# A change to a kernel

A Trainium2 kernel in Tile. Each change is traced through the code before it is run; then its result is given, and at the end why.

## The inputs

From the reference program:

~~~python
D_MODEL = 1024
BATCH = 1
SEQ = 512
DEPTH = 1
GRID_W = 64
CTX_LEN = 256
DN_HEADS = 4
DN_DK = 128
DN_DV = 128
DN_QK = DN_HEADS * DN_DK
DN_WIDTH = DN_HEADS * DN_DV
DN_CONV_DIM = 2 * DN_QK + DN_WIDTH
SHORT_CONV = 7
CHUNK = 64
CF_CH = 512
CF_K = 31
D_MIX = DN_WIDTH + CF_CH
OFF_Z = DN_CONV_DIM
OFF_BA = OFF_Z + DN_WIDTH
OFF_CF = OFF_BA + 4 * DN_HEADS
D_IN = OFF_CF + 2 * CF_CH
N_EXPERTS = 64
TOP_K = 6
N_GROUPS = 8
TOPK_GROUPS = 4
D_EXPERT = 256
D_SHARED = 256
ROUTED_SCALE = 2.5
MOE_BLOCK = 128
EPS = 1e-6
DEPTH_2 = 2
HEAD_DIM = 64
D_MIX_2 = D_MODEL
N_GH = 4
GROUP_W = N_GH * HEAD_DIM
IDX_HEADS = 8
IDX_DIM = 64
TOPK_MAX = 256
RET_THETA = 10000.0
GLA_DK = HEAD_DIM // 2
GLA_RANK = 16
GLA_TAU = 16.0
DIFF_DK = HEAD_DIM // 2
ROPE_THETA = 500000.0
ROPE_FRAC = 4
D_FF = 4 * D_MODEL
Q_BLOCK = 128
NEG_INF = -1e30
IN_COLS = sum(IN_SPLITS)
_drawn_inputs = setup_inputs
def setup_inputs(seed=0):
    out = dict(first_inputs(seed))
    for name, value in second_inputs(seed + 1).items():
        if name != "x":
            out[name + "_2"] = value
    return out
def setup_inputs(seed=0):
    import zlib
    import numpy as np
    out = dict(_drawn_inputs(seed))
    spreads = {}
    factors = {'c_ctx': 3.892,
     'dn_norm_g': 2.672,
     'cf_ln_g': 2.974,
     'cf_ln_b': 3.465,
     'attn_pre_g_2': 2.794,
     'attn_post_g_2': 5.723,
     'mlp_pre_g_2': 5.631,
     'mlp_post_g_2': 5.83,
     'gla_ba_2': 5.307,
     'lam_q1_2': 5.341,
     'lam_k1_2': 4.022,
     'lam_q2_2': 8.0,
     'lam_k2_2': 6.051,
     'head_norm_g_2': 5.362}
    for name, (base, spread) in spreads.items():
        noise = np.random.default_rng([zlib.crc32(name.encode()), seed]).standard_normal(out[name].shape)
        drawn = base * np.exp(spread * noise) if base else spread * noise
        out[name] = jnp.asarray(drawn.astype(out[name].dtype))
    for name, factor in factors.items():
        out[name] = (out[name] * factor).astype(out[name].dtype)
    return out
~~~

## The kernel

This version passes the check below. Parts that the changes do not touch are left out, as marked.

~~~python
import math
from contextlib import ExitStack
import numpy as np
import concourse.bass as bass
import concourse.tile as tile
from concourse import mybir
F32 = mybir.dt.float32
F32R = mybir.dt.float32r
BF = mybir.dt.bfloat16
I32 = mybir.dt.int32
U32 = mybir.dt.uint32
AF = mybir.ActivationFunctionType
OP = mybir.AluOpType
# ... lines 14 to 16 left out
P = 128
T = 512
NT = 4
D = 1024
# ... lines 21 to 23 left out
NE = 64
CAP = 128
BIG = 1.0e6
# ... lines 27 to 32 left out
FIRST = 2
TWICE = (2, 3)
# ... lines 35 to 37 left out
RINGB = 1
# ... lines 39 to 41 left out
CAPS = (128, 128, 96, 80, 72, 64, 56, 48, 48, 40, 40, 32, 32, 24, 24, 16)
# ... lines 43 to 45 left out
def _consts():
    c = {}
    r = np.arange(P)
    ch, pos = r // 64, r % 64
    same = ch[:, None] == ch[None, :]
# ... lines 51 to 129 left out
    at = np.cumsum((0,) + cuts)
# ... lines 131 to 171 left out
class Kern:
    def __init__(self, tc, ins, outs):
        self.tc, self.nc, self.I, self.O = tc, tc.nc, ins, outs
# ... lines 175 to 179 left out
        self.behind, self.held = [], []
    def pool(self, name, bufs=1, space=None, es=None, side=None):
# ... lines 182 to 195 left out
        return self.psum.tile(list(shape), dt, tag=tag, name="ps_" + tag, bufs=self.banks[tag])
# ... lines 197 to 202 left out
        self.psum = self.pool("psum", space=PSUM, es=self.pses)
# ... lines 204 to 217 left out
        self.at = {}
# ... lines 219 to 232 left out
    def C(self, name):
        return self.at[name]
# ... lines 235 to 250 left out
    def split(self, hi, lo, src, eng=None):
# ... lines 252 to 254 left out
        raw = (pool or self.ring).tile([P, KD * RING_W], F32, tag="raw", name="raw")
# ... lines 256 to 273 left out
    def mm3(self, out, wh, wl, xh, xl, first, last):
        mm = self.nc.tensor.matmul
        i = mm(out, wh, xh, start=first, stop=False)
        if self.behind:
            self.tc.add_manual_dep(self.behind.pop().ins, i.ins.name, mybir.DependencyInfo(mybir.DependencyClass.NoSync, mybir.DependencyReason.DATA), reason="order")
# ... lines 279 to 300 left out
        nc.vector.tensor_scalar(b, v.bitcast(I32), 1, None, op0=OP.logical_shift_right)
# ... lines 302 to 321 left out
    def on_rows(self, pool, col):
        dst = pool.tile([P, D], F32, name="cb")
# ... lines 324 to 329 left out
    def first_mods(self, es, a1, a2, ct):
# ... lines 331 to 333 left out
        scr = [self.hl.tile([P, D], F32, tag="wl", name="mdt") for _ in range(2)]
# ... lines 335 to 340 left out
        for j, raw in zip(range(8), raws):
# ... lines 342 to 366 left out
    def stats(self, x, n, pool, tag):
# ... lines 368 to 382 left out
        nc.vector.tensor_scalar(v, p, 1.0 / D, EPS, op0=OP.mult, op1=OP.add)
# ... lines 384 to 387 left out
    def mod_tile(self, k, x, A, B, rb, dst, n, pool, tp=None):
# ... lines 389 to 412 left out
    def block1_mix(self):
        nc, I = self.nc, self.I
# ... lines 415 to 426 left out
        self.ring = self.pool("ring", bufs=2, es=esr, side="right")
# ... lines 428 to 455 left out
        def chunk(c0, n, cuts=(P, P)):
            v = self.load_w(w_in, c0, n)
            o, parts = 0, []
            for m in cuts:
                wh, wl = (self.hl.tile([P, KD * P], F32R, tag=x, name=x)[:, :KD * m].rearrange("p (k n) -> p k n", k=KD) for x in ("wh", "wl"))
                self.split(wh, wl, v[:, :, o:o + m], nc.gpsimd)
                parts.append((wh, wl))
# ... lines 463 to 465 left out
        def mods(pool, n=2):
            i = done[0]
            done[0] += n
            raw = pool.tile([P, n * D], F32, tag="raw" if n == 2 else "rawm", name="rawm", bufs=1 if n == 1 else None)
            nc.sync.dma_start(raw, I["w_mod"][:, D * (16 + i):D * (16 + i + n)])
# ... lines 471 to 479 left out
        for act, nt, dst in ((hc, 2, self.bac), (hx, 4, self.bax)):
# ... lines 481 to 497 left out
        for p in range(2):
            R = self.preps([(Sc, t, d, self.kcc, self.vcc, None, (work[0][d], pair[0][d]), "c0%d" % d) for d, t in ((0, p), (1, 1 - p))])
# ... lines 500 to 513 left out
        for j in range(2):
            for mm, w in enumerate(chunk(2064 + j * 256, 256)):
                nc.scalar.copy(self.cfy[:, 2 * j + mm], tile_p(w, 0))
            mods(self.ring)
            for _ in range(3):
                mods(rm, 1)
        for j in range(2):
# ... lines 521 to 524 left out
            mods(self.ring)
            for _ in range(3):
                mods(rm, 1)
        for j in range(2):
            for mm, w in enumerate(chunk(1536 + j * 256, 256)):
                nc.scalar.activation(self.zs[:, 2 * j + mm], tile_p(w, 0), AF.Silu)
            mods(self.ring)
            for _ in range(3):
# ... lines 533 to 535 left out
        work.append(self.delta_work(1, esr, "right"))
# ... lines 537 to 542 left out
        R = {}
        hd = [[[], []] for _ in range(2)]
        for zs in ((0, 1), (2, 3)):
            got = self.preps([(Sx, t, d, self.kc, self.vcm, self.qc, (work[z % 2][d], pair[z if z < 2 else 2 * (z - 2)][d]), "c%d%d" % (z % 2, d))
                              for z in zs for d, t in ((0, z), (1, 3 - z))])
            R.update({z: got[2 * j:2 * j + 2] for j, z in enumerate(zs)})
# ... lines 549 to 575 left out
            ps = [self.ps(tag=n) for n in ("c00", "c01", "c10", "c11")]
# ... lines 577 to 591 left out
    def delta_scalars(self, pool, nt, ba, kc, qc, tag, work):
        nc = self.nc
        t_ = lambda n, *shp, dt=F32: pool.tile([P] + list(shp), dt, name=tag + n)
        bav = ba.rearrange("p t (d x h) -> p t d x h", d=2, x=2)
        zz = t_("zz", nt, 2, 2, 4)
# ... lines 597 to 601 left out
        e, u, l, w = (t_(k, n) for k in ("e", "u", "l", "w"))
# ... lines 603 to 614 left out
        sp = l.rearrange("p (t d x h) -> p t d x h", t=nt, d=2, x=2)
        lnb, g = t_("lnb", nt, 8), t_("g", nt, 8)
        for d in range(2):
            c = slice(d * 4, d * 4 + 4)
            nc.vector.tensor_scalar(lnb[:, :, c], sp[:, :, d, 0], -1.0, None, op0=OP.mult)
            nc.vector.tensor_mul(g[:, :, c], sp[:, :, d, 1], bcm(self.nega[:, c], nt))
        def lnr(src, m):
            p = self.ps((P, nt, 4))
            for h in range(4):
                sq = work.tile([P, 4, P], F32, tag="vb" if h % 2 else "kb", name="sq").rearrange("p b c -> p (b c)")[:, :nt * P]
                nc.scalar.activation(sq, src[:, h], AF.Square)
                for t in range(nt):
                    nc.tensor.matmul(p[:, t, h:h + 1], sq[:, t * P:(t + 1) * P], self.ones1, start=True, stop=True)
            o = t_(m, nt, 4)
# ... lines 629 to 635 left out
        for t in range(nt):
            for d in range(2):
                c = slice(d * 4, d * 4 + 4)
                nc.tensor.matmul(gp[:, 0, t, c], self.C("tri%d" % d), g[:, t, c], start=True, stop=True)
            nc.tensor.matmul(gp[:, 1, t, :], self.C("same"), g[:, t, :], start=True, stop=True)
            for i in range(2):
                nc.tensor.matmul(gl[:, i, t, :], self.C("half%d" % i), g[:, t, :], start=True, stop=True)
        gc, gt = t_("gc", nt, 8), t_("gt", nt, 8)
        nc.vector.tensor_copy(gc, gp[:, 0])
        nc.vector.tensor_sub(gt, gp[:, 1], gc)
        r["gle"] = t_("gle", 2, nt, 8)
        nc.scalar.activation(r["gle"], gl, AF.Exp)
        lk8, nb, rb, sw, sk = (t_(k, nt, 8) for k in ("lk8", "nb", "rb", "sw", "sk"))
# ... lines 649 to 655 left out
        sb = t_("sb", nt, 8)
# ... lines 657 to 660 left out
        if qc is not None:
            lq = lnr(qc, "lq")
            rq = t_("rq", nt, 8)
# ... lines 664 to 669 left out
    def prep(self, S, t, d, kc, vc, qc, pools, stream):
# ... lines 671 to 678 left out
        e4 = bcm(self.C("estack"), 4)
        mm = nc.tensor.matmul
        def decays(key, mask, tag=None):
# ... lines 682 to 684 left out
            mm(p, self.C("same"), f(e), start=True, stop=False)
# ... lines 686 to 712 left out
        R = {}
# ... lines 714 to 736 left out
        off = lambda dst, name: diag(dst, lambda o, hs: nc.gpsimd.tensor_mul(o, n[hs], bcm(self.C(name)[hs], 4)))
        n4 = w_("n4", "erow")
        nc.gpsimd.tensor_mul(n4, n, bcm(self.C("b4"), 4))
# ... lines 740 to 743 left out
        for _ in range(2):
# ... lines 745 to 764 left out
        R["w"] = dp.tile([P, 4, P], F32, tag="wt", name="wt")
# ... lines 766 to 769 left out
    def preps(self, args):
        gens = [self.prep(*a) for a in args]
        out = [next(g) for g in gens]
        for g in gens:
            for _ in g:
                pass
        return out
    def step(self, S, R, st, d, t, i, first, last, o=None, o_first=False):
# ... lines 778 to 811 left out
    def delta_work(self, i, es, side=None):
        out = []
        for d in range(2):
# ... lines 815 to 818 left out
            out.append((dw, L))
# ... lines 820 to 822 left out
    def delta_consts(self, db):
# ... lines 824 to 831 left out
        for m, n in ((self.mstrict, "mstrict"), (self.mincl, "mincl")):
            for d in range(2):
                nc.gpsimd.tensor_copy(m[:, d], bcm(self.C(n)[:, d * 64:d * 64 + 64], 4))
        f = lambda a: a.rearrange("p d h i -> p d (h i)")
        self.mstrict, self.mincl = f(self.mstrict), f(self.mincl)
    def conformer(self, pool):
        nc = self.nc
        ys = []
        for t in range(4):
            src = self.cfy[:, t]
            y = pool.tile([P, T], F32, tag="cfc%d" % t, name="cfc")
            w = lambda j: self.V("cf_dw_w", (15 + j) * 4 + t)
            nc.vector.tensor_scalar(y, src, w(0), self.V("cf_dw_b", t), op0=OP.mult, op1=OP.add)
            for j in range(1, 8):
                m = T - 64 * j
                nc.vector.scalar_tensor_tensor(y[:, :m], src[:, 64 * j:], w(j), y[:, :m], op0=OP.mult, op1=OP.add)
                nc.vector.scalar_tensor_tensor(y[:, 64 * j:], src[:, :m], w(-j), y[:, 64 * j:], op0=OP.mult, op1=OP.add)
            ys.append(y)
# ... lines 850 to 904 left out
    def rms(self, xk, pool, n=KD, d=D, tag="rm", w=T):
# ... lines 906 to 909 left out
    def route(self, logits, R):
        nc, I = self.nc, self.I
# ... lines 912 to 922 left out
        nc.vector.tensor_reduce(m1, g(sel), axis=AX.X, op=OP.max)
        nc.vector.tensor_tensor(g(a), g(sel), bcl(m1, E8), op=OP.is_equal)
        nc.vector.tensor_reduce(c, g(a), axis=AX.X, op=OP.add)
        nc.vector.scalar_tensor_tensor(f(b), f(a), NEG, f(sel), op0=OP.mult, op1=OP.add)
        nc.vector.tensor_reduce(m2, g(b), axis=AX.X, op=OP.max)
# ... lines 928 to 939 left out
        nc.vector.tensor_mul(fx(y), fx(y), bcm(self.C("lower8"), NT))
        nc.vector.tensor_add(x, x, y)
        k = t3("rk", NT, G)
        nc.vector.tensor_reduce(k, x, axis=AX.X, op=OP.add)
# ... lines 944 to 954 left out
        W = sc
        nc.vector.tensor_mul(W, sc, S)
        ws = t3("rws", NT)
        nc.vector.tensor_reduce(ws, W, axis=AX.X, op=OP.add)
        nc.vector.reciprocal(ws, ws)
        nc.vector.tensor_scalar(ws, ws, 2.5, None, op0=OP.mult)
        nc.vector.tensor_mul(W, W, bcl(ws, NE))
# ... lines 962 to 967 left out
        pos, x4, y4 = b, fx(x), fx(y)
        nc.vector.scalar_tensor_tensor(pos, pp, 1.0, S, op0=OP.add, op1=OP.mult)
        nc.vector.tensor_scalar(pos, pos, -1.0, None, op0=OP.add)
        cp = self.ps((P, NE), tag="y")
        for t in range(NT):
            nc.tensor.matmul(cp, self.onesb, Sb[:, t], start=t == 0, stop=t == NT - 1)
# ... lines 974 to 976 left out
        c64 = lambda n: self.C(n)[:NE, :NE]
        cnt, keyc = t3("rcnt", 1)[:NE], t3("rkeyc", 1)[:NE]
        key, more, same, perm = (x4[:NE, q] for q in range(4))
        nc.vector.tensor_copy(cnt, cc[:NE, 0:1])
        nc.vector.tensor_add(key, cp[:NE], self.C("bias")[:NE])
        nc.vector.tensor_add(keyc, cnt, self.C("biasc")[:NE])
        nc.vector.tensor_scalar(same, key, keyc, None, op0=OP.is_equal)
        nc.vector.tensor_scalar(more, key, keyc, None, op0=OP.is_lt)
        nc.vector.tensor_mul(same, same, c64("before"))
# ... lines 986 to 989 left out
        cp = self.ps((P, 3, NE), tag="y")
        nc.tensor.matmul(cp[:, 0], self.C("pidx")[:NE].to_broadcast([NE, P]), perm, start=True, stop=True)
        nc.tensor.matmul(cp[:, 1], cnt.to_broadcast([NE, P]), perm, start=True, stop=True)
        nc.vector.tensor_copy(R["eid"], cp[:, 0])
        nc.vector.tensor_copy(R["eidi"], cp[0:1, 0])
        cc = self.ps((P, 8), tag="y")
        nc.tensor.matmul(cc[:NE, 0:1], perm, cnt, start=True, stop=True)
        for src, dst in ((pos, R["pos"]), (W, R["W"])):
            p = self.ps((P, NT, P), tag="tp")
            for t in range(NT):
                nc.tensor.transpose(p[:NE, t], src[:, t], self.ident)
# ... lines 1001 to 1006 left out
        def blocks(dst, cnt, cap, tmp):
            nc.vector.tensor_tensor(dst, cnt, cap, op=OP.is_gt)
            for q in range(1, -(-(T - CAPS[-1]) // CAP)):
                nc.vector.scalar_tensor_tensor(tmp, cap, float(CAP * q), cnt, op0=OP.add, op1=OP.is_lt)
                nc.vector.tensor_add(dst, dst, tmp)
        nb, tmp, nbc, cr = y4[:, 0], y4[:, 1], t3("rnbc", 1), t3("rcx", 1)
        blocks(nb, cp[:, 1], self.C("caps"), tmp)
        nc.vector.tensor_copy(cr[:NE], cc[:NE, 0:1])
        blocks(nbc[:NE], cr[:NE], self.C("capc")[:NE], tmp[:NE, 0:1])
        nc.tensor.matmul(cp[:, 2], nbc[:NE].to_broadcast([NE, P]), c64("before"), start=True, stop=True)
        nc.vector.tensor_copy(R["start"], cp[:, 2])
        nc.vector.tensor_add(R["end"], R["start"], nb)
        nc.vector.tensor_reduce(R["nov"], nb, axis=AX.X, op=OP.add)
        aux = R["aux"]
        nc.gpsimd.tensor_copy(aux[:, :, :, 0], self.C("pidx").unsqueeze(2).to_broadcast([P, NT, NE]))
        for t in range(NT):
            nc.gpsimd.memset(aux[:, t, :, 1], float(t))
        nc.gpsimd.memset(aux[:, :, :, 2], 1.0)
        self.parts(aux[:, :, :, 3:6], R["W"], a)
        es.close()
    def parts(self, dst, W, tmp):
        nc = self.nc
        d = lambda q: dst[:, :, :, q] if len(dst.shape) == 4 else dst[:, :, q]
        nc.vector.tensor_copy(d(0), W)
        nc.vector.tensor_sub(tmp, W, d(0))
        nc.vector.tensor_copy(d(1), tmp)
        nc.vector.tensor_sub(tmp, tmp, d(1))
        nc.vector.tensor_copy(d(2), tmp)
    def slots(self, pos, aux, n, cap, pool, tag, bufs):
        nc = self.nc
        p = self.ps((P, n, 6), tag="sl")
        for j in range(n):
            oh = pool.tile([P, NT, CAP], BF, tag="oneh", name="oneh", bufs=3)[:, :, :cap]
            nc.vector.tensor_tensor(oh, bcm(self.C("iota128")[:, :cap], NT), bcl(pos(j), cap), op=OP.is_equal)
# ... lines 1041 to 1058 stand in the diff
            if isinstance(ring, list):
                ring.append(ring.pop(0))
            raw = (ring[-1] if isinstance(ring, list) else ring).tile([P, KD * RING_W], F32, tag="raw", name="raw")
            self.loaded = (eng or self.nc.sync).dma_start(raw[:, :2048], w[:, 2048 * i:2048 * i + 2048])
            out.append(raw[:, :2048].rearrange("p (k n) -> p k n", k=k))
        return out[1:] + out[:1]
    def gather(self, src):
        xg = self.xgs[self.nxg % len(self.xgs)][:src.shape[0]]
        self.nxg += 1
# ... lines 1068 to 1074 stand in the diff
        wg, wu, wd = W
        lo, hi = slice(0, cap), slice(64, 64 + cap)
        xT = pool.tile([P, KD, CAP], F32, tag="xT", name="xT", bufs=2)[:, :, :cap]
        for j in range(2):
            p = self.ps((P, 4, cap), tag="tp")
            for k in range(4):
                nc.tensor.transpose(p[:, k], xg[:, (4 * j + k) * P:(4 * j + k + 1) * P], self.ident[:cap, :cap])
            nc.scalar.copy(xT[:, 4 * j:4 * j + 4], p)
        yield
        pair = cap <= 64
# ... lines 1085 to 1095 left out
        h = pool.tile([CAP, 256], F32, tag="eh", name="eh", bufs=2)[:cap]
        nc.scalar.activation(h, gate, AF.Silu)
        nc.vector.scalar_tensor_tensor(h, h, wt, up, op0=OP.mult, op1=OP.mult)
        yield
        hT = pool.tile([P, 2, CAP], F32, tag="ehT", name="ehT", bufs=2)[:, :, :cap]
        p = self.ps((P, 2, cap), tag="tp")
        for k in range(2):
            nc.tensor.transpose(p[:, k], h[:, k * P:(k + 1) * P], self.ident[:cap, :cap])
        nc.vector.tensor_copy(hT, p)
        yield
        y = pool.tile([CAP, D], F32, tag="ey", name="ey", bufs=2)[:cap]
        ps = [self.ps(tag="y")] * 2 if pair else [self.ps(tag="y") for _ in range(2)]
        os_ = [ps[0][lo], ps[1][hi if pair else lo]]
        for k in range(2) if pair else ():
            for n, o in enumerate(os_):
                mm(o, hT[:, k], wd[:, k, n * T:(n + 1) * T], start=k == 0, stop=k == 1)
        for n, o in enumerate(os_):
# ... lines 1113 to 1120 stand in the diff
        cp = self.pool("moec", es=es)
        self.consts("moe", cp, nc.gpsimd)
        self.trib = cp.tile([P, P], BF, name="trib")
# ... lines 1124 to 1131 stand in the diff
        self.alias = {"tp": ["c00", "c01"], "gu": ["c10", "c11"], "y": ["ax", "st0", "st1"], "sl": ["dn"]}
        ahead = self.pool("ringA", bufs=6, es=es)
        sp = self.sp = self.pool("slots", es=es)
        es1 = self.es1
        self.subs = (nc.gpsimd,)
        self.esh.close()
        h = self.h2
        b = self.pool("moe1", es=es1, side="right")
        self.hlM = self.pool("hlM", bufs=1, es=es1, side="right")
        R["aux"] = cp.tile([P, NT, NE, 6], BF, name="Raux")
        self.xgs = [cp.tile([CAP, D], F32, name="xg%d" % i) for i in range(4)]
# ... lines 1143 to 1151 stand in the diff
        nc.scalar.copy(lt, self.mtile(self.rw, 0, h, m=NE))
        lg = self.ps((P, NT, NE))
        for t in range(NT):
            nc.tensor.transpose(lg[:, t], lt[:, t * P:(t + 1) * P], self.ident[:NE, :NE])
# ... lines 1156 to 1168 stand in the diff
            due.setdefault(max(0, at - 6), []).append(g)
        def sl(e, n, b=0):
            pos = R["pos"][:, :, e:e + n]
            if b:
                q = sp.tile([P, NT, n], F32, name="pos2")
# ... lines 1174 to 1182 stand in the diff
        for g in due.pop(0, ()):
            sl(*g)
        for i in range(3):
            start(i)
        esb = ExitStack()
        ring = [self.pool("ringB", bufs=RINGB, es=esb)] * RINGB + [ahead] * 6
        self.hl, self.nhl = [self.hlM, self.hlS, self.hlS, self.hlM], 0
        for j in range(2):
# ... lines 1191 to 1197 stand in the diff
            g = b.tile([P, T], F32, tag="sg_", name="sg_", bufs=2)
            nc.scalar.activation(g, self.mtile(self.wgu[0, m], 0, h), AF.Silu)
            nc.vector.tensor_mul(g, g, self.mtile(self.wgu[1, m], 0, h))
            self.split(s_h[0][:, m], s_h[1][:, m], g)
        for m in range(KD):
            p = self.ps(tag="gu" if m % 2 else "y")
            for k in range(2):
                c = slice(m % 4 * P, m % 4 * P + P)
                self.mm3(p, wd[m // 4][0][:, k, c], wd[m // 4][1][:, k, c], s_h[0][:, k], s_h[1][:, k], k == 0, k == 1)
            nc.vector.scalar_tensor_tensor(self.x[:, m], p, self.gt2[:, m:m + 1], self.x[:, m], op0=OP.mult, op1=OP.add)
        es1.close()
        b2 = self.pool("moe2", es=esb)
        ring += [self.pool("ringD", bufs=RINGD, es=esb)] * RINGD
        ov = cp.tile([P, 1], F32, name="ov")
        left = cp.tile([P, 1], I32, name="left")
        def begin(i):
# ... lines 1214 to 1220 stand in the diff
        self.sc_2 = self.cst.tile([P, KD], F32, name="sc_2")
        nc.scalar.activation(self.sc_2, self.V("c_2", 0, KD), AF.Silu)
        self.pend = self.mods(0, range(0, MODS_B * 256, 256), [ring] * MODS_B)
        begin(0)
        for i in range(n + 1):
            for g in due.pop(i, ()):
                sl(*g)
            if i + 3 < n:
                start(i + 3)
            if i == 48:
                self.cb = self.on_rows(b2, lambda k: self.sc_2[:, k:k + 1])
            if i >= 50 and i % 4 == 0:
                self.pend.pop(0)()
            if i + 1 < n:
                begin(i + 1)
            if i:
                next(runs[i - 1])
            if i < n:
                next(runs[i])
            if i:
                for _ in runs[i - 1]:
                    pass
        for f in self.pend:
            f()
        nc.vector.tensor_copy(left, R["nov"])
# ... lines 1246 to 1253 stand in the diff
        esb.close()
        es.close()
    def moe_ahead(self):
        es = self.es1 = ExitStack()
        self.ring = self.pool("ringW", bufs=2, es=es, side="right")
        self.hlS = self.pool("hlS", bufs=2, es=es, side="right")
        self.mr = self.pool("moer", es=es, side="right")
        self.sqa = self.mr.tile([P, T], F32, name="sqa")
# ... lines 1262 to 1268 stand in the diff
        self.esh = ExitStack()
        self.mhw = self.pool("mhw", es=self.esh, side="right")
    def norm_half(self, i):
        nc, h, bh = self.nc, self.h2, self.mhw
        if not i:
            nc.vector.scalar_tensor_tensor(self.A2, self.ss2[:, 8:16], 1.0, self.V("g_ffn", 0, 8), op0=OP.add, op1=OP.mult)
        self.alias["tp"] = ["c00", "c01"] if i else ["ax", "dn"]
        for k in range(KD):
# ... lines 1277 to 1286 left out
    def shared_ahead(self):
        I = self.I
        raw = self.ring.tile([P, KD * RING_W], F32, tag="raw", name="rw")[:, :KD * NE]
# ... lines 1290 to 1296 left out
        raw = self.load_w(I["shared"], 0, 256)
# ... lines 1298 to 1301 left out
    def square(self, k, i):
# ... lines 1303 to 1311 left out
        else:
            self.nsq.append(sq)
    def second_norm(self, i):
# ... lines 1315 to 1322 left out
        nc.vector.tensor_scalar(v, p, 1.0 / D, EPS, op0=OP.mult, op1=OP.add)
        self.rb = self.spread(self.rsqrt(v, self.mr, "nr%d" % i), 2, "st%d" % i)[:, :HT].rearrange("p (t i) -> p t i", i=P)
    def load_rows(self, pool):
        self.ys = [pool.tile([P, D], F32, name="ys%d" % t) for t in range(NT)]
        for t in range(NT):
            self.nc.sync.dma_start(self.ys[t], self.yrows[t * P:(t + 1) * P])
# ... lines 1329 to 1335 left out
    def expert_any(self, eid, ring, after=None):
        with self.tc.issue_after(after.ins) if after else ExitStack():
            ev = self.nc.sync.value_load(eid[0:1, 0:1], min_val=0, max_val=NE - 1)
        return self.expert_load(self.I["experts"][bass.ds(ev, 1)].rearrange("o p n -> (o p) n"), ring)
    def overflow(self, R, ov, pool, bufs=1):
        nc = self.nc
        t_ = lambda n, *s, dt=F32, k=1: pool.tile([P] + list(s), dt, tag="o" + n, name="o" + n, bufs=k)
        oh, a, b3 = t_("oh", NE), t_("a", NE), t_("b3", NT, NE)
        val, eid, blk, s1 = (t_(n, 1) for n in ("val", "eid", "blk", "s1"))
        nc.vector.tensor_scalar(oh, R["start"], ov, None, op0=OP.is_le)
        nc.vector.scalar_tensor_tensor(oh, R["end"], ov, oh, op0=OP.is_gt, op1=OP.mult)
        nc.vector.tensor_reduce(val, oh, axis=AX.X, op=OP.add)
        nc.vector.tensor_mul(a, oh, R["eid"])
        nc.vector.tensor_reduce(eid, a, axis=AX.X, op=OP.add)
        nc.vector.tensor_mul(a, oh, R["start"])
        nc.vector.tensor_reduce(s1, a, axis=AX.X, op=OP.add)
        nc.vector.tensor_sub(blk, ov, s1)
        nc.vector.tensor_mul(a, oh, self.C("caps"))
        nc.vector.tensor_reduce(s1, a, axis=AX.X, op=OP.add)
        nc.vector.scalar_tensor_tensor(blk, blk, float(CAP), s1, op0=OP.mult, op1=OP.add)
        nc.vector.tensor_scalar(s1, val, -BIG, BIG, op0=OP.mult, op1=OP.add)
        nc.vector.tensor_add(blk, blk, s1)
        eidi = t_("eidi", 1, dt=I32, k=bufs)
        nc.vector.tensor_copy(eidi, eid)
        def pick(src, n):
            o = t_(n, NT)
            nc.vector.tensor_mul(b3, src, bcm(oh, NT))
            nc.vector.tensor_reduce(o, b3, axis=AX.X, op=OP.add)
            return o
        pos, W = pick(R["pos"], "pos"), pick(R["W"], "W")
        nc.vector.tensor_scalar(pos, pos, blk, None, op0=OP.subtract)
        aux = t_("aux", NT, 6, dt=BF)
        nc.vector.tensor_copy(aux, R["aux"][:, :, 0])
        tmp = t_("tmp", NT)
        self.parts(aux[:, :, 3:6], W, tmp)
        return self.slots(lambda j: pos, lambda j, t: aux[:, t], 1, CAP, self.sp, "os", bufs) + (eidi,)
    def positions(self, w):
        nc, I = self.nc, self.I
        pi = w.tile([P, T], I32, name="posi")
        nc.gpsimd.dma_start(pi, bass.AP(tensor=I["positions_2"].tensor, offset=I["positions_2"].offset, ap=[[0, P], [1, T]]))
# ... lines 1376 to 1378 left out
    def rope_tables(self, w, pf, q):
        nc = self.nc
        c1 = 6.28125
        c2 = float(np.float32(2 * math.pi - c1))
        c2 = float(np.float32(round(c2 * 2 ** 20) / 2 ** 20))
        c3 = float(2 * math.pi - c1 - c2)
        magic = 1.5 * 2 ** 23
        an, n, r, m = (w.tile([P, T], F32, tag="rw" + k, name="rw" + k) for k in "anrm")
        nc.vector.tensor_scalar(an, pf, self.C("inv")[:, q:q + 1], None, op0=OP.mult)
# ... lines 1388 to 1395 left out
        for src, name, dst in ((r, "sin", self.sin), (m, "cos", self.cos)):
            nc.vector.tensor_scalar(src, src, lim, -lim, op0=OP.min, op1=OP.max)
            o = self.tab.tile([P, T], F32, name="%s%d" % (name, q))
            nc.scalar.activation(o, src, AF.Sin)
            dst.append(o)
    def rope(self, p, q, o, scale=None, lo=0):
# ... lines 1402 to 1409 left out
        nc.tensor.matmul(r, self.C("rot%d" % q), x, start=True, stop=True)
# ... lines 1411 to 1439 left out
    def softmax_rows(self, s, W, pool, tag):
        nc = self.nc
        m = pool.tile([P, 1], F32, tag=tag + "m", name="smm", bufs=2)
        nc.vector.tensor_reduce(m, s, axis=AX.X, op=OP.max, negate=True)
        e = pool.tile([P, T], F32, tag=tag + "e", name="sme", bufs=2)
        z = pool.tile([P, 1], F32, tag=tag + "z", name="smz", bufs=2)
        nc.scalar.activation(e[:, :W], s, AF.Exp, bias=m, accum_out=z)
        nc.vector.reciprocal(z, z)
        return e[:, :W], z
# ... lines 1449 to 1462 left out
    def head_out(self, i, centre, pool, gate=None):
        nc = self.nc
        y = self.yf[:, i]
        if centre:
            c = self.ps(tag="a")
            nc.tensor.matmul(c, self.C("centre"), y, start=True, stop=True)
# ... lines 1469 to 1472 left out
        for t in range(NT):
            nc.tensor.matmul(p[:, t], sq[:, t * P:(t + 1) * P], self.C("head2"), start=True, stop=True)
# ... lines 1475 to 1486 left out
    def dsa(self, l, w_in, y, b, out):
# ... lines 1488 to 1490 left out
        def dup(p, rest, dst, scale=None):
# ... lines 1492 to 1495 left out
            mm(c, self.C("dup")[:64], x[:64], start=True, stop=True)
            mm(r, self.C("rotd")[:64], x[:64], start=True, stop=True)
# ... lines 1498 to 1511 left out
        def pairs(p, q, k, t, last=True):
            x, hs = q
            W, c = (t + 1) * P, slice((t - 1) * P, t * P)
            mm(p[:, :W], x[:, c], k[0][:, :W], start=True, stop=False)
            mm(p[:, :W], x[hs, c], k[1][hs, :W], start=False, stop=last)
# ... lines 1517 to 1524 left out
        ps = [self.ps(tag=tag) for _, _, _, tag in specs]
# ... lines 1526 to 1532 left out
        qi.append(index(self.mtiles([(w3[0], 0, P, "pj")], self.h, lo=(P,))[0], 3))
# ... lines 1534 to 1538 left out
        def scores(t):
            W = (t + 1) * P
            acc[t] = b.tile([P, W], F32, name="a_acc%d" % t)
            for h in range(8):
                p = self.ps()
                pairs(p, qi[h // 2][h % 2], ki, t)
                if h == 0:
                    nc.vector.tensor_scalar(acc[t], p[:, :W], 0.0, wi[:, t, 0:1], op0=OP.max, op1=OP.mult)
                else:
                    r = rr[h % 2]
                    nc.scalar.activation(r[:, :W], p[:, :W], AF.Relu)
                    nc.vector.scalar_tensor_tensor(acc[t], r[:, :W], wi[:, t, h:h + 1], acc[t], op0=OP.mult, op1=OP.add)
            nc.gpsimd.memset(acc[t][0:64, W - 64:], NEG)
# ... lines 1552 to 1560 left out
        def attend(t):
            W = (t + 1) * P
            for m in range(2):
                pts = []
                for i in range(2):
                    p = self.ps()
                    mm(p[:, :W], q[m][half[i], t * P:(t + 1) * P], kk[half[i], :W], start=True, stop=False)
                    mm(p[:, :W], self.identb, drop[t], start=False, stop=True)
                    e, z = self.softmax_rows(p[:, :W], W, b, "a")
                    nc.vector.tensor_scalar(e, e, z, None, op0=OP.mult)
                    pts.append(self.transposed_weights(e, t, b))
# ... lines 1572 to 1576 left out
        for t in range(1, NT):
            mine, other = largest(t), attend(t - 1)
            for _ in mine:
                next(other)
            for _ in other:
# ... lines 1582 to 1584 left out
        for _ in attend(3):
# ... lines 1586 to 1588 left out
    def retention(self, w_in, y, b, out):
# ... lines 1590 to 1606 left out
        dec = self.C("decay").rearrange("p (h n) -> p h n", h=4)
        for m in range(2):
            for t in range(NT):
                W = (t + 1) * P
                ss = []
                for i, hs in enumerate(half):
# ... lines 1613 to 1616 left out
                    nc.vector.tensor_mul(s[:, :t + 1].rearrange("p d i -> p (d i)"), p[:, :W], dec[:, 2 * m + i, :W])
                    ss.append([s[:, t - j] for j in range(t + 1)])
# ... lines 1619 to 1628 left out
        nc.vector.scalar_tensor_tensor(dst, t, 1.0, p, op0=OP.add, op1=OP.mult)
    def gla(self, l, w_in, y, b, out):
        nc, I = self.nc, self.I
# ... lines 1632 to 1637 left out
        at = b.tile([16, T], F32, tag="c_d", name="c_at", bufs=2)
        nc.scalar.copy(at, self.mtile(self.chunk(w_in, 2504, 16)[0], 0, self.h, m=16, tag="pj"))
# ... lines 1640 to 1660 left out
        for t in range(NT):
            mm(bp[:, t * P:(t + 1) * P], ln[:, t], self.C("tri0"), start=True, stop=True)
# ... lines 1663 to 1709 left out
        for n in range(7):
# ... lines 1711 to 1714 left out
            nc.vector.tensor_mul(sn, p, self.C("hmask"))
            if n:
                nc.vector.scalar_tensor_tensor(sn, S[n], el[:, n:n + 1], sn, op0=OP.mult, op1=OP.add)
            S.append(sn)
# ... lines 1719 to 1738 left out
    def diff(self, l, w_in, y, b, out):
        nc, I = self.nc, self.I
# ... lines 1741 to 1748 left out
        nc.vector.tensor_reduce(ls, lp, axis=AX.X, op=OP.add)
# ... lines 1750 to 1760 left out
        for m in range(2):
            for t in range(NT):
                W = (t + 1) * P
                pts = []
                for i in range(2):
                    es_ = []
                    for c in range(2):
                        o = 64 * i + 32 * c
                        p = self.ps()
                        mm(p[:, :W], q[m][o:o + 32, t * P:(t + 1) * P], kk[m][o:o + 32, :W], start=True, stop=False, tile_position=(o, 0))
                        mm(p[:, W - P:W], self.rowb[o:o + 1, 0], self.rowb[o:o + 1, 1], start=False, stop=True, tile_position=(o, 0))
                        es_.append(self.softmax_rows(p[:, :W], W, b, "d%d" % c))
# ... lines 1773 to 1776 left out
                    pts.append(self.transposed_weights(e0, t, b))
                self.weigh(pts, v, [slice((2 * m + i) * 64, (2 * m + i + 1) * 64) for i in range(2)], t, y[:, m])
            out(m)
    def mods(self, l, cols, rings=None, n=2):
        def piece(c0, ring):
            if isinstance(ring, list):
                ring.append(ring.pop(0))
            raw = (ring[-1] if isinstance(ring, list) else ring or self.ring).tile([P, n * D], F32, tag="raw", name="rawm")
            self.nc.sync.dma_start(raw, self.I["mod_w_2"][l][:, KD * c0:KD * c0 + n * D])
# ... lines 1786 to 1798 left out
    def layer(self, l):
        nc, I = self.nc, self.I
# ... lines 1801 to 1816 left out
        for tag, side, name, gi, run in (
# ... lines 1818 to 1822 left out
            if name == "dif":
                self.step_ = 4
                self.stream = "a"
                ring = self.pool("mraw", bufs=1, es=esm, side=here)
                self.cb = self.on_rows(ring, lambda k: self.sc_2[:, k:k + 1])
                self.stream = tag
                self.pend = self.mods(l, range(MODS_1 * 256, 6 * D, 256) if l else range(MODS_B * 256, 5 * D, 256), [ring] * 24)
# ... lines 1830 to 1847 left out
        b2 = self.pool("lay4", es=es2, side=here)
# ... lines 1849 to 1858 left out
        if l == 0:
            ring = self.pool("mraw", bufs=1, es=es2, side=here)
            self.cb = self.on_rows(ring, lambda k: self.sc_2[:, k:k + 1])
        for g in range(4):
# ... lines 1863 to 1865 left out
            f = [[b2.tile([P, T], F32R, tag=n, name=n, bufs=8) for _ in range(KD)] for n in ("ffh", "ffl")]
            for js in ((0,), (1,), (2,), (3,)) if g else ((0, 1), (2,), (3,)):
                j = js[0]
                ws = [self.chunk(I["mlp_w1_2"][l], g * D + q * 256, 256) for q in js]
# ... lines 1870 to 1874 left out
                else:
                    ps = [self.ps() for _ in specs]
# ... lines 1877 to 1883 left out
            if l == 0 and g == 0:
                self.step_ = 2
                self.pend = self.mods(0, range(5 * D, 6 * D, P), [ring] * 8, 1) + self.mods(1, range(0, MODS_1 * 256, P), [ring] * 48, 1)
            for j in range(4 if g < 3 else 2):
                w = self.chunk(I["mlp_w2_2"][l], g * D + j * 256, 256)
# ... lines 1889 to 1894 left out
        ws = [self.chunk(I["mlp_w2_2"][l], g * D + j * 256, 256) for j in range(2, 4)]
# ... lines 1896 to 1902 left out
        def tile(i, s):
            p = self.ps()[:, :HT]
            for k in ks:
                x = [h[k] if isinstance(h, list) else h[:, k] for h in act]
                self.mm3(p, ws[i][0][:, k], ws[i][1][:, k], x[0][:, s], x[1][:, s], k == ks[0], k == ks[-1])
            put(o[:, 4 + i, s], p)
            bt.add(4 + i, s)
# ... lines 1910 to 1925 left out
    def own_squares(self, pool, tags):
# ... lines 1927 to 1936 left out
        nc.vector.tensor_scalar(self.sx, p, 1.0 / D, EPS, op0=OP.mult, op1=OP.add)
    def arrive(self):
# ... lines 1939 to 1953 left out
        for a in (0, HT):
            s = slice(a, a + HT)
            self.stream = "pj"
            p = [self.ps((P, 2), tag="a") for _ in range(n)]
# ... lines 1958 to 1964 left out
            for t in range(n):
                nc.vector.tensor_scalar(v[:, t:t + 1], p[t][:, 0:1], 1.0 / D, EPS, op0=OP.mult, op1=OP.add)
            r = self.rsqrt(v, pool, "vr%d" % a)
            nc.vector.tensor_mul(u, r, r)
            for t in range(n):
                nc.vector.scalar_tensor_tensor(u[:, t:t + 1], p[t][:, 1:2], 1.0 / D, u[:, t:t + 1], op0=OP.mult, op1=OP.mult)
# ... lines 1971 to 1979 left out
            rbs.append(rb)
            last.append(i)
# ... lines 1982 to 1989 left out
    def tables(self):
        nc = self.nc
        self.consts("two", self.tab, nc.sync)
        self.lev = self.tab.tile([P, len(GLA_LEVELS) + 1, 64], I32, name="lev")
        self.rowb = self.tab.tile([P, 2, P], BF, name="rowb")
        self.mask0b = self.tab.tile([P, P], BF, name="mask0b")
        with ExitStack() as e1:
            self.consts("pre", self.pool("pre", es=e1), nc.sync)
            nc.vector.tensor_copy(self.lev.rearrange("p l i -> p (l i)"), self.C("levels"))
            nc.vector.tensor_copy(self.rowb[:, 0], self.C("row0"))
            nc.vector.tensor_copy(self.rowb[:, 1], self.C("row1"))
            nc.vector.tensor_copy(self.mask0b, self.C("mask0"))
    def block2(self):
        nc, I = self.nc, self.I
        es = ExitStack()
        self.ring = self.pool("ringC", bufs=2, es=es)
# ... lines 2006 to 2030 left out
        dst = [self.acc[:, i, s] for i in range(self.n)]
# ... lines 2032 to 2097 left out
~~~

## The check

Each version is built for the chip and then run in the instruction-level simulator with its race detector on. The run must end, and the outputs must be finite and agree with the reference within bounds. A version can fail by a data race, a semaphore race, a deadlock, NaN or inf, wrong values, a read of memory that it has not written, or a refusal by the build. The simulator fills memory that was never written with NaN and refuses most reads of bytes that still belong to an earlier tile. Tile gives a tile its slot at its first write; tiles of one tag take their slots in the order in which the code first writes them, while other ready work may be reordered; a deadlock over slots is found when the kernel is built.

## Change 1, to the kernel above

~~~diff
--- before.py
+++ after.py
@@ -1041,18 +1041,16 @@
             for t in range(NT):
                 nc.tensor.matmul(p[:cap, j], oh[:, t], aux(j, t), start=t == 0, stop=t == NT - 1)
         t_ = lambda m, *s, dt=F32, k=bufs: pool.tile([P] + list(s), dt, tag=tag + m, name=tag + m, bufs=k)[:cap]
-        v, a, iv, u = t_("v", n, 6, k=2), t_("a", n, k=2), t_("iv", n, k=2), t_("u", n, k=2)
-        src, dst, wt = t_("src", n, dt=I32), t_("dst", n, dt=I32), t_("wt", n)
+        v, a, iv = t_("v", n, 6, k=2), t_("a", n, k=2), t_("iv", n, k=2)
+        src, wt = t_("src", n, dt=I32), t_("wt", n)
         nc.vector.tensor_copy(v, p[:cap])
         nc.vector.scalar_tensor_tensor(a, v[:, :, 1], 128.0, v[:, :, 0], op0=OP.mult, op1=OP.add)
         nc.vector.tensor_scalar(iv, v[:, :, 2], -1.0, 1.0, op0=OP.mult, op1=OP.add)
-        nc.vector.scalar_tensor_tensor(u, iv, BIG, a, op0=OP.mult, op1=OP.add)
-        nc.vector.tensor_copy(src, u)
-        nc.vector.scalar_tensor_tensor(u, iv, self.spare[:cap], a, op0=OP.mult, op1=OP.add)
-        nc.vector.tensor_copy(dst, u)
+        nc.vector.scalar_tensor_tensor(a, iv, BIG, a, op0=OP.mult, op1=OP.add)
+        nc.vector.tensor_copy(src, a)
         nc.vector.tensor_add(wt, v[:, :, 3], v[:, :, 4])
         nc.vector.tensor_add(wt, wt, v[:, :, 5])
-        return src, dst, wt
+        return src, wt
     def expert_load(self, w, ring=None, eng=None):
         out = []
         for i, k in ((2, 2), (0, KD), (1, KD)):
@@ -1068,7 +1066,7 @@
         self.nc.gpsimd.indirect_dma_start(out=xg, out_offset=None, in_=self.hrows,
                                           in_offset=bass.IndirectOffsetOnAxis(ap=src, axis=0), bounds_check=T - 1, oob_is_err=False)
         return xg
-    def expert(self, W, dst, wt, xg, pool):
+    def expert(self, W, src, wt, xg, pool):
         nc = self.nc
         mm = nc.tensor.matmul
         cap = xg.shape[0]
@@ -1113,8 +1111,8 @@
             for k in () if pair else range(2):
                 mm(o, hT[:, k], wd[:, k, n * T:(n + 1) * T], start=k == 0, stop=k == 1)
             (nc.vector.tensor_copy if n else nc.scalar.copy)(y[:, n * T:(n + 1) * T], o)
-        nc.gpsimd.indirect_dma_start(out=self.yrows, out_offset=bass.IndirectOffsetOnAxis(ap=dst, axis=0), in_=y,
-                                     in_offset=None, bounds_check=T + P - 1, oob_is_err=True, compute_op=OP.add)
+        nc.gpsimd.indirect_dma_start(out=self.yrows, out_offset=bass.IndirectOffsetOnAxis(ap=src, axis=0), in_=y,
+                                     in_offset=None, bounds_check=T - 1, oob_is_err=False, compute_op=OP.add)
     def moe(self):
         nc, I = self.nc, self.I
         es = ExitStack()
@@ -1124,8 +1122,6 @@
         self.onesb = cp.tile([P, P], BF, name="onesb")
         nc.gpsimd.tensor_copy(self.trib, self.C("before"))
         nc.gpsimd.tensor_copy(self.onesb, self.C("ones"))
-        self.spare = cp.tile([P, 1], F32, name="spare")
-        nc.gpsimd.tensor_scalar(self.spare, self.C("pidx"), float(T), None, op0=OP.add)
         R = {n: cp.tile([P] + s, F32, name="R" + n) for n, s in
              (("pos", [NT, NE]), ("start", [NE]), ("end", [NE]), ("nov", [1]), ("W", [NT, NE]), ("eid", [NE]))}
         R["eidi"] = cp.tile([1, NE], I32, name="Reidi")
@@ -1143,9 +1139,8 @@
         self.nxg = 0
         for x in self.xgs:
             nc.gpsimd.memset(x, 0.0)
-        for i in range(0, T + P, CAP):
-            n = min(CAP, T + P - i)
-            nc.scalar.dma_start(self.yrows[i:i + n], self.xgs[0][:n])
+        for i in range(0, T, CAP):
+            nc.scalar.dma_start(self.yrows[i:i + CAP], self.xgs[0])
         Ws = [self.expert_load(I["experts"][e], ahead, nc.scalar) for e in range(FIRST)]
         self.stream = "y"
         lt = b.tile([NE, T], F32, tag="sg_", name="lt", bufs=2)
@@ -1156,13 +1151,15 @@
         self.stream = "sl"
         self.route(lg, R)
         got = {}
-        long, short = [e for e in range(FIRST, NE) if CAPS[e // 4] > 64], [e for e in range(NE) if CAPS[e // 4] <= 64]
+        long = [e for e in range(FIRST, NE) if CAPS[e // 4] > 64 and e not in TWICE]
+        long[8:8] = TWICE
+        short = [e for e in range(NE) if CAPS[e // 4] <= 64]
         seq = list(range(FIRST))
         while long or short:
-            seq += long[:1] + short[:2]
+            seq += short[:2] + long[:1]
             del long[:1], short[:2]
         lists = [(e, b) for e in seq for b in range(2 if e in TWICE else 1)]
-        groups = [(e, 4 if e in (0, 60) else 8, 0) for e in (0,) + tuple(range(4, NE, 8))] + [(TWICE[0], len(TWICE), 1)]
+        groups = [(0, FIRST, 0), (TWICE[0], len(TWICE), 0), (TWICE[0], len(TWICE), 1)] + [(e, min(8, NE - e), 0) for e in range(4, NE, 8)]
         due = {}
         for g in groups[1:]:
             at = min(i for i, (e, q) in enumerate(lists) if g[0] <= e < g[0] + g[1] and q == g[2])
@@ -1174,9 +1171,9 @@
                 nc.vector.tensor_scalar(q, pos, -float(CAP), None, op0=OP.add)
                 pos = q
             for j, x in enumerate(zip(*[[a[:, j:j + 1] for j in range(n)] for a in self.slots(
-                    lambda j: pos[:, :, j], lambda j, t: R["aux"][:, t, e + j], n, CAPS[e // 4], sp, "s2" if b else "s", 1 if b else 5)])):
+                    lambda j: pos[:, :, j], lambda j, t: R["aux"][:, t, e + j], n, CAPS[e // 4], sp, "s2" if b else "s3" if e < 4 else "s", 1 if e < 4 else 5)])):
                 got[e + j, b] = [q[:CAPS[(e + j) // 4]] for q in x]
-        sl(0, 4)
+        sl(*groups[0])
         xg = {}
         def start(i):
             xg[i] = self.gather(got[lists[i]][0])
@@ -1191,7 +1188,8 @@
             self.wgu[j, 1] = self.split_w(self.raws[j][:, :, P:])[0]
         wd = self.split_w(self.load_w(I["shared"], 512, 256).rearrange("p a b -> p (a b)").rearrange("p (k n) -> p k n", k=2))
         Ws = dict(enumerate(Ws))
-        Ws[FIRST] = self.expert_any(R["eidi"][:, FIRST:FIRST + 1], ring, self.loaded)
+        e = seq[FIRST]
+        Ws[e] = self.expert_any(R["eidi"][:, e:e + 1], ring, self.loaded)
         s_h = [b.tile([P, 2, T], F32R, name=n) for n in ("s_hh", "s_hl")]
         self.stream = "gu"
         for m in range(2):
@@ -1214,7 +1212,7 @@
             e, b = lists[i]
             if e not in Ws:
                 Ws[e] = self.expert_any(R["eidi"][:, e:e + 1], ring, self.loaded)
-            runs.append(self.expert(Ws[e], *got[e, b][1:], xg.pop(i), b2))
+            runs.append(self.expert(Ws[e], *got[e, b], xg.pop(i), b2))
             next(runs[i])
         runs = []
         n = len(lists)
@@ -1246,8 +1244,8 @@
         nc.vector.memset(ov, 0.0)
         n = nc.values_load(left[0:1, 0:1], min_val=0, max_val=NE)
         with self.tc.For_i(0, n, 1):
-            src, dst, wt, eid = self.overflow(R, ov, b2)
-            for _ in self.expert(self.expert_any(eid, ahead), dst, wt, self.gather(src), b2):
+            src, wt, eid = self.overflow(R, ov, b2)
+            for _ in self.expert(self.expert_any(eid, ahead), src, wt, self.gather(src), b2):
                 pass
             nc.vector.tensor_scalar(ov, ov, 1.0, None, op0=OP.add)
         self.subs = (nc.gpsimd, nc.vector, nc.vector)
@@ -1262,7 +1260,7 @@
         self.nsq = []
         dr = self.pool("moed", space=DRAM)
         self.hrows = dr.tile([T, D], F32, name="hrows")
-        self.yrows = dr.tile([T + P, D], F32, name="yrows")
+        self.yrows = dr.tile([T, D], F32, name="yrows")
         b = self.pool("moeh", es=es, side="right")
         self.h2 = [b.tile([P, KD, T], F32R, name=n) for n in ("mhh", "mhl")]
         self.A2 = b.tile([P, KD], F32, name="A2")
~~~

### Trace

1. Hunks in order.
- `slots`: drops `u` and `dst`, forms the gather index in place in `a`, and returns `src, wt`.
- `expert`: the parameter `dst` becomes `src`. The scatter indexes with `src`, with `bounds_check=T - 1` and `oob_is_err=False`.
- `moe` setup: `self.spare` goes, and the zero fill covers 4 blocks of 128 rows.
- Ordering: `long`, `seq` and `groups` change, and tag "s3" is new.
- First `sl`: it becomes `sl(*groups[0])`.
- Prefetch: `Ws[FIRST]` becomes `Ws[seq[FIRST]]`.
- `begin` and the `For_i` body follow the two-tuple.
- `yrows`: shape [512, 1024] instead of [640, 1024].

2. Index arithmetic. `v[:, :, 2]` is 1 for a filled slot and 0 for an empty one, so `iv` is 0 or 1. For token t=3, row 5, `a` = 3*128+5 = 389, and the in-place `scalar_tensor_tensor(a, iv, BIG, a)` leaves 389. An empty slot has `a` = 0 and becomes 1000000. Both are below 2^24, so the int32 copy is exact. Output and second input are the same access pattern with one SBUF range, so no shifted overlap arises. `iv` and `a` both start at partition 0. Nothing later in `slots` reads the un-offset `a`, since `wt` comes from `v`. This closes.

3. Does the scatter still add only real rows? Filled slots carry 0..511, inside `T - 1`. Empty ones carry 1000000 and are out of bounds, with `oob_is_err=False`. The gather uses the same form on the same column, with an error-free skip. Within one DMA the Trainium skill (DMA: Bandwidth & Descriptors) wants unique indices, because duplicates of an accumulate keep one addend. Filled slots name distinct tokens of one expert. The many equal 1000000 entries are dropped rather than written, so they add nothing. How an accumulating scatter treats a skipped index beyond that, the Trainium skill does not say, but the operands state it.

4. Could an empty slot poison a real row? Row s of `y` depends only on row s of `xg` through the transposes, and is scattered only by index s. The contents of `xg` there are old rows or `memset(x, 0.0)`, hence finite. No NaN path opens.

5. Who reads `yrows` rows 512..639 now? The fill loop runs i = 0, 128, 256, 384 with exactly 128 rows each, and `xgs[0]` has CAP = 128 rows. `load_rows` reads `t * P` for t = 0..3, ending at 512. The scatter bound is 511. All 512 rows are written before use, and none beyond is named.

6. Order by hand. CAPS[e // 4] > 64 holds for e < 20 (128, 128, 96, 80, 72). `long` = 4..11, 2, 3, 12..19, 18 entries. `short` = 20..63, 44 entries. `seq` = 0, 1, 20, 21, 4, 22, 23, 5, ... Round r starts at 2+3r for r up to 17, and rounds 18..21 hold shorts only. The length is 2+18+44 = 64, each expert once, so `lists` has 66 entries as before.

7. Positions. Expert 2 is round 8, at seq index 2+24+2 = 28, so `lists[28]` = (2,0) and `lists[29]` = (2,1). Expert 3 is at seq 31, giving lists 32 and 33. Expert 12 is at seq 34, list 36. Due times (first use minus 6):
- (2,2,0) at 22 and (2,2,1) at 23.
- Group 4 is first used at 4 and group 20 at 2, so both fall at 0.
- Group 28 at 8, 36 at 20, 12 at 30.
- Group 44: first use 40, due 34. Group 52: 52, due 46. Group 60: 62, due 56.

8. Is `got` filled before each reader? The first gathers are lists 0, 1, 2, that is experts 0, 1, 20. `sl(*groups[0])` gives 0 and 1, and `due.pop(0, ())` gives group 20 before `start(i)`. At trip 25, `start(28)` wants (2,0), filled at trip 22. At trip 26, (2,1) was filled at 23. At trip 59, `start(62)` wants expert 60, filled at 56. The last, list 65, is started at trip 62. No KeyError and no unwritten index.

9. Tag "s3" has `bufs` 1 for `src` and `wt`, and two groups use it: (0,2) and (2,2,0). Can the second wait on something behind itself? The readers of the first are gathers 0 and 1 and the expert steps with the scatters of runs 0 and 1. Runs[0] finishes at trip 1 and runs[1] at trip 2, while the second group is first written at trip 22. All releases precede it in code, so there is no slot cycle. "s2" has a single user. `src` now lives through the scatter, and step 10 counts that.

10. Tag "s" has 5 slots. First-write order is 4, 20, 28, 36, 12, 44, 52, 60. The sixth (44, trip 34) needs a freed slot; group 4's last expert 11 is at list 2+21+2 = 25, finished at trip 26. The seventh (52, trip 46) needs a second; group 20 is last used by expert 27 at 12. The eighth (60, trip 56) needs a third; group 28 is last used by expert 35 at seq 24. Each release is earlier in code.

11. Caps per group. Group 4 computes at 128 and slices 8..11 to 96. Group 12 computes at 80 and slices 16..19 to 72. `(0, 2)` and `(2, 2)` use CAPS[0] = 128. The slice never exceeds the computed rows, and `gather` takes the row count from the sliced `src`. The second block subtracts 128, matching the cap of ranks 2 and 3. In PSUM, n = 2 needs 48 bytes in tag "sl".

12. Weight prefetch. `e = seq[FIRST]` = 20, and `Ws[20]` is loaded from `eidi` column 20. `begin(2)` has lists[2] = (20,0) and finds it. `begin(3)` loads 21 at trip 2. Its ring tiles may reuse expert 1's slots, of which that of `wd` still has readers in runs[1] traced later in the same trip. Do those readers wait on this load? They use expert 1's weights, `xg` and `wt`, all issued earlier; the load sits on the sync queue and later loads sit behind it. The adjacent trips i and i+1 overlapping was already how weights of successive experts met the ring. RINGD is in an unprinted line, but no dependency returns from runs[1] to the load, so this is delay and not a cycle. Expert 2 keeps its tiles across (2,0) and (2,1); `begin(29)` loads nothing, so the pressure falls there.

13. Later ring users. `self.pend` pops at i = 52, 56, 60, 64. Both doubled entries are past by then, so the number of loads done is unchanged. The name `e` in `moe` is shadowed by the parameters in `sl` and by the local in `begin`, so no closure captures a wrong value.

14. Signatures. `self.expert(Ws[e], *got[e, b], xg.pop(i), b2)` passes W, src, wt, xg, pool. `overflow` returns `slots(...) + (eidi,)`, three values, unpacked into `src, wt, eid`. The loop gathers and scatters with the same `src` tile, and Tile orders the tile's reuse.

15. Space. Gone are `u` and `dst` for "s", "s2" and "os", and `spare`. New are five small "s3" tiles, about 320 bytes at 32-byte padding, against about 450 removed. There is no growth.

16. Values. The summation order into `yrows` changes, an fp32 rounding effect only. Each (expert, block) is still added once, and the overflow constants are untouched.

17. Weighing. No fault was met. The riskiest new access is the accumulating scatter through `src` with skipped indices, closed by `bounds_check=T - 1, oob_is_err=False` and the 1000000 of `iv, BIG, a`. Next is the single-slot "s3", closed by the release at trip 2 against the write at trip 22. The forecast is that the version passes.

Verdict before the run: it passes the check (chance of passing: 88 in 100).

### Result

The version passed the check. It also gave the right result on a Trainium2 chip.

## Why change 1 passed

A near version deadlocked:

~~~text
DeadlockException: Deadlock detected!
Tile raw_6300 (needed by I-6301, InstDMACopy from kernel.py::1060) is waiting for a slot of tag 'raw' (without tag= or offset=, a tile's tag is its name) of pool 'ringB' (bufs=1); all of that tag's slots are held by raw_5971.
Tile xT_6439 (needed by I-6445, InstTensorCopy from kernel.py::1080) is waiting for a slot of tag 'xT' (without tag= or offset=, a tile's tag is its name) of pool 'moe2' (bufs=2); all of that tag's slots are held by xT_6304, xT_6372.
Tile ps_c00_6507 (needed by I-6508, InstMatmult from kernel.py::1079) is waiting for a slot of tag 'c00' of pool 'psum' (bufs=1); all of that tag's slots are held by ps_c00_6446.
[cut]
~~~

From that version to this one:

~~~diff
--- before.py
+++ after.py
@@ -1189,5 +1189,6 @@
         wd = self.split_w(self.load_w(I["shared"], 512, 256).rearrange("p a b -> p (a b)").rearrange("p (k n) -> p k n", k=2))
         Ws = dict(enumerate(Ws))
-        Ws[FIRST] = self.expert_any(R["eidi"][:, FIRST:FIRST + 1], ring, self.loaded)
+        e = seq[FIRST]
+        Ws[e] = self.expert_any(R["eidi"][:, e:e + 1], ring, self.loaded)
         s_h = [b.tile([P, 2, T], F32R, name=n) for n in ("s_hh", "s_hl")]
         self.stream = "gu"
~~~

The place most easily broken is the weight prefetch before the main loop. `seq += short[:2] + long[:1]` makes `lists[2]` expert 20, and with `long[8:8] = TWICE` expert 2 moves to `lists[28]`, so the early load must follow `seq`. `e = seq[FIRST]` does that. Its first raw, the `wd` weights (`expert_load` starts at index 2), takes the only 'ringB' slot. After its three loads the ring is four `ahead`, 'ringB', two `ahead`, then `ringD`, so the fifth later load returns to 'ringB'. Now that is expert 4's second load, in `begin(4)`, and it waits only for expert 20, finished at trip 3.

The near version prefetched `FIRST`, expert 2. `begin(2)` then loads 20 and `begin(3)` loads 21, whose second load is the fifth. It needs the slot that expert 2 holds until the down projection of its second block, `lists[29]`, at trip 30, which lies behind expert 21. The message says raw_6300 waits for 'ringB' (bufs=1), held by raw_5971: likely those two loads. The waits on 'xT' and 'c00' are then likely the work queued behind. The rule: a slot is held until its tile's last use, and, from the setting, tiles of one tag are first written in code order. Nothing of the near version reaches a chip.

The trace in hindsight. The deciding step is 12, with the order counted in 6: it finds `Ws[20]` prefetched and read by `begin(2)`. It did not ask what prefetching expert 2 would do, nor place 'ringB' in the rotation. Its "no dependency returns from runs[1] to the load" set the unprinted `RINGD` aside and leaned on how the earlier code met the ring; the five-load count needs no `RINGD`, though it takes `mods`, partly unprinted, to issue no load before its pieces are popped. The passing run settles the doubts on ring order, the single-slot "s3", and the accumulating scatter with skipped indices, on which step 3 said the skill was silent; the chip run agrees for these inputs.

To carry over. When a change reorders the consumers of a rotating weight ring, check that whatever is prefetched ahead of the loop is the next one consumed, and count the loads until the single-slot pool comes round again.
